# A change to a kernel

A Trainium2 kernel in raw Bass. Each change is traced through the code before it is run; then its result is given, and at the end why.

## The inputs

From the reference program:

~~~python
D_MODEL = 1024
BATCH = 1
SEQ = 256
DEPTH = 2
N_MIXERS = 2
N_EVEN = (DEPTH + 1) // 2
N_ODD = DEPTH // 2
NORM_EPS = 1e-6
RWKV_HEAD_DIM = 64
RWKV_HEADS = D_MODEL // RWKV_HEAD_DIM
LORA_DECAY = 64
LORA_AAA = 64
LORA_MV = 32
LORA_GATE = 160
LNX_EPS = 64e-5
N_SHIFT_MIX = 6
S5_GROUP = 16
S5_GROUPS = D_MODEL // S5_GROUP
S5_STATE = 64
S5_DT_MIN = 1e-3
S5_DT_MAX = 1e-1
S5_EIG_MAX = -1e-4
D_FF = 2816
N_EXPERTS = 8
TOP_K = 2
D_EXPERT = 3584
MOE_BLOCK = 256
kernel_name = 'rwkv7_s5_moe_hybrid'
~~~

The reference program's inputs, by name, type and shape:

~~~text
x: float32 [1, 256, 1024]
norm_mix: float32 [2, 1024]
norm_ffn: float32 [2, 1024]
final_norm: float32 [1024]
rwkv_mu: float32 [1, 6, 1024]
rwkv_w_rkv: float32 [1, 3, 1024, 1024]
rwkv_w0: float32 [1, 1024]
rwkv_w1: float32 [1, 1024, 64]
rwkv_w2: float32 [1, 64, 1024]
rwkv_a0: float32 [1, 1024]
rwkv_a1: float32 [1, 1024, 64]
rwkv_a2: float32 [1, 64, 1024]
rwkv_g1: float32 [1, 1024, 160]
rwkv_g2: float32 [1, 160, 1024]
rwkv_k_k: float32 [1, 1024]
rwkv_k_a: float32 [1, 1024]
rwkv_r_k: float32 [1, 16, 64]
rwkv_lnx_w: float32 [1, 1024]
rwkv_lnx_b: float32 [1, 1024]
rwkv_w_o: float32 [1, 1024, 1024]
rwkv_v0: float32 [0, 1024]
rwkv_v1: float32 [0, 1024, 32]
rwkv_v2: float32 [0, 32, 1024]
s5_lam_re: float32 [1, 64, 64]
s5_lam_im: float32 [1, 64, 64]
s5_log_step: float32 [1, 64]
s5_b_re: float32 [1, 64, 64, 16]
s5_b_im: float32 [1, 64, 64, 16]
s5_c_re: float32 [1, 64, 16, 64]
s5_c_im: float32 [1, 64, 16, 64]
s5_d: float32 [1, 1024]
s5_w_glu: float32 [1, 1024, 2048]
s5_b_glu: float32 [1, 2048]
ffn_gate: float32 [1, 1024, 2816]
ffn_up: float32 [1, 1024, 2816]
ffn_down: float32 [1, 2816, 1024]
moe_router: float32 [1, 1024, 8]
moe_gate: float32 [1, 8, 1024, 3584]
moe_up: float32 [1, 8, 1024, 3584]
moe_down: float32 [1, 8, 3584, 1024]
~~~

## The kernel

This version passes the check below. Parts that the changes do not touch are left out, as marked.

~~~python
from contextlib import ExitStack
import math
import numpy as np
import concourse.bass as bass
from concourse import mybir
F32 = mybir.dt.float32
F32R = mybir.dt.float32r
I32 = mybir.dt.int32
U32 = mybir.dt.uint32
ALU = mybir.AluOpType
ACT = mybir.ActivationFunctionType
AX_X = mybir.AxisListType.X
P = 128
D = 1024
T = 256
KC = D // P
HEADS, HD = 16, 64
FF, FE, NEXP = 2816, 3584, 8
STATES = 64
CH = 64
# ... lines 21 to 24 left out
NSQ = 16
NFFN = FF // P
NGLU = 8
T_FFN, T_GLU = NSQ, NSQ + NFFN
FM = FE // P
WIDE, NARROW = 3 * D, 2 * D
# ... lines 31 to 36 left out
C_TOK = C_IOTA + 128
C_E8 = C_TOK + 256
C_RST = C_E8 + 8
C_MAG = C_RST + 512
C_END = C_MAG + 8
# ... lines 42 to 61 left out
def build(nc, xT, prm_d, con_d, wsq, wffn, wglu, wmoe, lora1_d, lora2_d, s5p_d, s5b_d, s5c_d, rout_d, out_d):
    with ExitStack() as ctx:
        base = 16512
        usable = 229368
        def at(name, shape, dt, off_kb=None, off=None):
            o = base + (int(off_kb * 1024) if off is None else off)
            n = int(np.prod(shape[1:])) * 4
            assert o + n <= usable, (name, o, n)
            return nc.alloc_sbuf_tensor_at(name, shape, dt, offset=o)
        def sem(name):
            return ctx.enter_context(nc.semaphore(name))
        RAW = at("RAW", [P, 2, WIDE], F32, 0)
        WHI = at("WHI", [P, 2, WIDE], F32R, 24)
        WLO = at("WLO", [P, 2, WIDE], F32R, 48)
        HT = at("HT", [P, KC, T], F32, 72)
        CON = at("CON", [P, C_END], F32, 80)
# ... lines 78 to 150 left out
        RAWM = at("RAWM", [P, 2, WIDE], F32, r(0))
        XTH = at("XTH", [P, 2, D], F32R, r(24))
        XTL = at("XTL", [P, 2, D], F32R, r(32))
        XGH = at("XGH", [P, KC, P], F32R, r(40))
        XGL = at("XGL", [P, KC, P], F32R, r(44))
        MSG = at("MSG", [P, 2, P], F32, r(48))
        MHF = at("MHF", [P, 2, P], F32, r(49))
        MHH = at("MHH", [P, 2, P], F32R, r(50))
        MHL = at("MHL", [P, 2, P], F32R, r(51))
        OH = at("OH", [P, D], F32R, r(52))
        OL = at("OL", [P, D], F32R, r(56))
        SEL = at("SEL", [P, 2, P], F32R, r(60))
        SELT = at("SELT", [P, T], F32R, r(61))
        ROUT = at("ROUT", [P, KC, 8], F32, r(63))
        RT = at("RT", [P, 2, 16, 16], F32, r(64))
        POS = at("POS", [P, 2, 16], F32, r(66))
# ... lines 167 to 173 stand in the diff
        ident, ones = CON[:, C_ID:C_ID + P], CON[:, C_ONE:C_ONE + P]
        head_ones = CON[:, C_HEAD:C_HEAD + P]
# ... lines 176 to 185 left out
        def S(name):
            if name not in names:
                names[name] = sem(name)
            return names[name]
# ... lines 190 to 192 left out
            def link(ins):
                count[0] += 1
                ins.then_inc(S(name), 1)
                eng.wait_ge(S(name), start + count[0])
# ... lines 197 to 199 left out
        def _(sp):
            def load(slot, src):
                sp.dma_start(RAW[:, slot, 0:src.shape[1]], src).then_inc(S(f"w_in{slot}"), 16)
            sp.dma_start(HT[:, :, :], xT).then_inc(S("x_in"), 16)
            sp.dma_start(PRM[:, :], prm_d).then_inc(S("const_in"), 16)
            sp.dma_start(CON[:, :], con_d).then_inc(S("const_in"), 16)
            load(0, wsq[0])
            load(1, wsq[1])
            sp.dma_start(LORA1[:, :, :], lora1_d).then_inc(S("lora_in"), 16)
# ... lines 209 to 230 stand in the diff
                sp.dma_start(dst, src).then_inc(S(f"m_in{r_}"), 16)
            sp.wait_ge(S("s_prod"), 1 + 64)
            sp.wait_ge(S("s_lin"), 1 + 32)
            moe_load(0, wmoe[0])
# ... lines 235 to 271 stand in the diff
                act.activation(NT[:, :], NT[:, :], ACT.Sqrt).then_inc(S("n_std"), 1)
            act.sem_inc(S("a_used"), 2)
            act.sem_inc(S("b_used"), 2)
            act.sem_inc(S("sq_out"), 2)
            act.sem_inc(S("y_out"), 1)
# ... lines 277 to 280 left out
            def split_x(m):
                act.wait_ge(S("mixed"), 8 * (m + 1))
                if m == 2:
                    act.wait_ge(S("a_used"), 2 + 4)
                act.activation(flat(XH[:, m % 2]), flat(XT[:, :, :]), ACT.Copy).then_inc(S("x_hi"), 1)
            def project_out(m, dest):
                with act.Fori(0, 2) as i:
                    for u in range(2):
                        act.wait_ge(S("a_used"), 2 + 4 * m + 2 * i + u + 1)
# ... lines 290 to 300 left out
            act.activation(TL[64:128, :], PS[64:128, 2, 0:T], ACT.Copy).then_inc(S("lora_act"), 1)
# ... lines 302 to 311 left out
            act.wait_ge(S("kk"), 1)
# ... lines 313 to 318 stand in the diff
                act.activation(flat(WI[:, :, :]), flat(CS[:, :, :]), ACT.Exp, scale=DECAY).then_inc(S("expd"), 1)
                act.wait_ge(S("ex"), i + 1)
                act.activation(flat(WX[:, :, :]), flat(WX[:, :, :]), ACT.Exp, scale=-DECAY).then_inc(S("expd"), 1)
                for u in range(2):
                    act.wait_ge(S("t_ps"), 2 * i + u + 1)
                    for b in range(2):
                        act.activation(VB[:, u, b, :, :], PS[:, 4 * u + b, 0:384].rearrange("p (a b) -> p a b", a=3),
                                       ACT.Copy).then_inc(S("t_sb"), 1)
                for l in range(1, LEVELS):
                    for u in range(2):
                        act.wait_ge(S("y_ps"), 12 * i + 2 * l + u + 1)
                        act.activation(flat(YS[:, u]), PS[:, 4 * u + 2, :], ACT.Copy).then_inc(S("y_sb"), 1)
# ... lines 331 to 345 left out
            act.activation(flat(FH[:, :, :]), flat(T1[:, :, :]), ACT.Copy).then_inc(S("f_hi"), 1)
# ... lines 347 to 356 left out
            act.wait_ge(S("h_out"), 4)
# ... lines 358 to 372 stand in the diff
            early_hi_a(T_FFN + 1, 1, T_FFN // 2)
# ... lines 374 to 377 left out
            for u in range(2):
# ... lines 379 to 384 stand in the diff
            for n in range(2):
# ... lines 386 to 392 left out
            with act.Fori(0, KC) as i:
                act.wait_ge(S("yq_ps"), 1 + 4 * i)
                for n, (src, scale) in enumerate(((BBT[:, 0, bass.ds(i, 1), :], 1.0), (BBT[:, 1, bass.ds(i, 1), :], 1.0),
                                                  (CRE[:, bass.ds(i * P, P)], 1.0), (CRE[:, bass.ds(i * P, P)], -1.0),
                                                  (CIM[:, bass.ds(i * P, P)], -1.0))):
                    if n < 2:
                        src = src.rearrange("p a b -> p (a b)")
                    act.activation(STG[:, n, :], src, ACT.Copy, scale=scale).then_inc(S("stg"), 1)
                act.activation(USTG[:, :], HN[:, bass.ds(i, 1), :].rearrange("p a b -> p (a b)"), ACT.Copy)\
                   .then_inc(S("stg"), 1)
            act.wait_ge(S("s_y"), 1 + KC)
# ... lines 404 to 409 stand in the diff
                act.wait_ge(S("a_used"), 2 + T_GLU + 2 * i + u + 1)
# ... lines 411 to 416 left out
            for u in range(2):
# ... lines 418 to 423 stand in the diff
            act.wait_ge(S("top"), 1)
            act.activation(RT[:, :, 7, 0:1], RT[:, :, 6, 0:1], ACT.Exp).then_inc(S("gate_exp"), 1)
# ... lines 426 to 468 stand in the diff
        def _(pe):
            def three(out, w, col, xh, xl, k_count=KC, first=True, last=True):
                mm = None
                for k in range(k_count):
                    wh = WHI[:, w, col + k * P:col + (k + 1) * P]
                    wl = WLO[:, w, col + k * P:col + (k + 1) * P]
                    for n, (a, b) in enumerate(((wh, xh(k)), (wh, xl(k)), (wl, xh(k)))):
                        mm = pe.matmul(out, a, b, start=first and k == 0 and n == 0,
                                       stop=last and k == k_count - 1 and n == 2)
                return mm
# ... lines 479 to 483 left out
            pe.sem_inc(S("yq_ps"), 1)
            pe.wait_ge(S("const_in"), 32)
# ... lines 486 to 492 stand in the diff
                    mm.then_inc(S("a_used"), 1)
# ... lines 494 to 520 left out
            def head_sums(src, bank, done):
                for j in range(KC):
                    mm = pe.matmul(half(bank + j // 2, j % 2), head_ones, src[:, j, :], start=True, stop=True)
                mm.then_inc(S(done), 1)
# ... lines 525 to 530 stand in the diff
# ... lines 531 to 569 left out
                for c in range(4):
                    b, po = c // 2, c % 2 * CH
                    tok, cols = slice(po, po + CH), slice(po, po + CH)
# ... lines 573 to 628 left out
# ... lines 629 to 644 stand in the diff
                    mm = three(half(u, h), u, h * D, lambda k: FH[:, k, :], lambda k: FL[:, k, :])
                mm.then_inc(S("a_used"), 1)
            def ffn_down(t, u, first):
                pe.wait_ge(S("b_lo"), t + 1)
# ... lines 649 to 659 left out
            with pe.Fori(1, NFFN // 2) as i:
                for u in range(2):
                    ffn_gate_up(i, u, True)
# ... lines 663 to 668 stand in the diff
# ... lines 669 to 672 left out
            with pe.Fori(0, KC) as i:
# ... lines 674 to 684 left out
                def read_out(q):
                    rows, cols = slice(32 * q, 32 * q + 32), slice(32 * q, 32 * q + 32)
# ... lines 687 to 698 left out
# ... lines 699 to 707 stand in the diff
                    mm = three(half(u, h), u, h * D, lambda k: FH[:, k, :], lambda k: FL[:, k, :])
                mm.then_inc(S("a_used"), 1)
# ... lines 710 to 712 left out
            with pe.Fori(1, NGLU // 2) as i:
# ... lines 714 to 719 stand in the diff
# ... lines 720 to 736 left out
# ... lines 737 to 748 stand in the diff
                for n in range(2):
                    for m, (x, w) in enumerate(((MHH, WHI), (MHH, WLO), (MHL, WHI))):
# ... lines 751 to 815 stand in the diff
            def norm(n, gain, dest):
                dve.wait_ge(S("n_sum"), n + 1)
                ts(NT[:, :], half(7, 0), 1.0 / D, NORM_EPS, ALU.mult, ALU.add).then_inc(S("n_var"), 1)
# ... lines 819 to 823 left out
            for name in ("s_g", "s_lin", "s_y", "h_moe", "o_lo"):
                dve.sem_inc(S(name), 1)
# ... lines 826 to 828 left out
            tt(XX[:, :, :], HNP[:, :, 0:T], HNP[:, :, 1:T + 1], ALU.subtract).then_inc(S("xx"), 1)
# ... lines 830 to 854 left out
            ts(flat(T2[:, :, :]), banks4, 1e-24, None, ALU.max).then_inc(S("kk"), 1)
# ... lines 856 to 859 left out
# ... lines 860 to 865 stand in the diff
                dve.tensor_tensor_scan(flat(CS[:, :, :]), CON[:, C_RST:C_RST + 512], flat(SG[:, pair, :]), 0.0,
                                       ALU.mult, ALU.add).then_inc(S("cs"), 1)
                dve.wait_ge(S("cs"), i + 1)
                tt(flat(WX[:, :, :]), flat(CS[:, :, :]), flat(SG[:, pair, :]), ALU.subtract).then_inc(S("ex"), 1)
# ... lines 870 to 977 left out
            link(tt(q(15), q(15), q(14), ALU.subtract))
# ... lines 979 to 992 stand in the diff
            early_lo_a(T_FFN + 1, 1)
            lo_b(0, 0, RAW[:, 0, :])
# ... lines 995 to 997 left out
            for u in range(2):
                ffn_step(NFFN // 2 - 1, u, False)
# ... lines 1000 to 1005 stand in the diff
            link(tt(tiles(PT1), tiles(BRE), coef(9), ALU.mult))
            link(tt(tiles(PT2), tiles(BIM), coef(15), ALU.mult))
            tt(BBR[:, :], PT1[:, :], PT2[:, :], ALU.subtract).then_inc(S("bb"), 1)
# ... lines 1009 to 1015 left out
            with dve.Fori(0, KC) as i:
                def table(x, q_):
                    return x[:, bass.ds(4 * i + q_, 1), :].to_broadcast([P, 2, T])
                for q_ in range(4):
# ... lines 1020 to 1028 left out
                    tt(SA[:, v, 1, :], SA[:, v, 1, :], SB_[:, v, 0, :], ALU.subtract).then_inc(S("s_rot"), 1)
# ... lines 1030 to 1035 left out
                hn = HN[:, bass.ds(i, 1), :].rearrange("p a b -> p (a b)")
# ... lines 1037 to 1042 stand in the diff
                stt(FHF[:, u, :], half(u, 0), prm("glu_a", t), FSG[:, u, :], ALU.add, ALU.mult).then_inc(S("g_mul"), 1)
                if ahead:
# ... lines 1045 to 1053 left out
            for u in range(2):
# ... lines 1055 to 1060 stand in the diff
            dve.wait_ge(S("logits"), 2)
            iota8 = CON[:, C_E8:C_E8 + 8]
# ... lines 1063 to 1072 left out
            dve.memset(GCOL[:, :, :], 0.0).then_inc(S("mask"), 1)
            dve.wait_ge(S("mask"), 1)
            dve.memset(GCOL[:, :, :], 0.0).then_inc(S("top"), 1)
# ... lines 1076 to 1085 left out
            for b in range(2):
# ... lines 1087 to 1089 left out
                link(ts(POS[:, b, 8:16], POS[:, b, 0:8], -float(P), None, ALU.add))
            v = lambda n, w=8: OV[0:1, n, 0:w]
# ... lines 1092 to 1150 stand in the diff
        def _(pool):
# ... lines 1152 to 1157 left out
            pool.sem_inc(S("s_prod"), 1)
            pool.wait_ge(S("xx"), 1)
            mix(XL0, 3, 1)
# ... lines 1161 to 1166 stand in the diff
            pool.wait_ge(S("p_zero"), 2)
            with pool.Fori(0, 4) as i:
                pair = bass.ds(2 * i, 2)
                pool.wait_ge(S("y_out"), 1 + 2 * i)
                pool.wait_ge(S("expd"), 3 * i + 2)
                tt(flat(BT[:, :, :]), flat(AG[:, pair, :]), flat(WI[:, :, :]), ALU.mult).then_inc(S("hat_p"), 1)
                tt(flat(KT[:, :, :]), flat(KQ[:, pair, :]), flat(WI[:, :, :]), ALU.mult).then_inc(S("hat_p"), 1)
                pool.tensor_copy(flat(VS[:, :, :]), flat(VV[:, pair, :])).then_inc(S("hat_p"), 1)
# ... lines 1175 to 1191 left out
            pool.wait_ge(S("f_lo"), 1)
# ... lines 1193 to 1198 stand in the diff
            magic = CON[:, C_MAG:C_MAG + 1].unsqueeze(2).to_broadcast([P, 4, T])
            quarter = CON[:, C_MAG + 1:C_MAG + 2].unsqueeze(2).to_broadcast([P, 4, T])
            step = chain(pool, "table_chain")
            for i in range(8):
# ... lines 1203 to 1210 left out
                tt(COS[:, four, :], TA, TB, ALU.subtract).then_inc(S("table"), 1)
                pool.wait_ge(S("table"), i + 1)
# ... lines 1213 to 1218 stand in the diff
                    v = q % 2
                    pool.wait_ge(S("s_g"), 1 + 8 * i + 2 * q + 2)
                    pool.wait_ge(S("yq_ps"), 1 + 4 * i if q < 2 else 4 * i + q)
                    pool.wait_ge(S("trig"), 2)
# ... lines 1223 to 1228 stand in the diff
    g = {k: np.asarray(v) for k, v in inputs.items()}
    col = lambda v: v.reshape(KC, P).T
# ... lines 1231 to 1234 left out
    def columns(w):
# ... lines 1236 to 1241 stand in the diff
    lora2 = np.zeros((P, 3, D), np.float32)
# ... lines 1243 to 1252 left out
    arrays = {
        "xT": g["x"][0].T.reshape(KC, P, T).transpose(1, 0, 2),
        "prm": np.stack([col(v) for v in vectors], axis=1).reshape(P, -1),
        "con": shape_constants(),
# ... lines 1257 to 1263 stand in the diff
        "s5p": np.stack([by_state(g["s5_lam_re"][0]), by_state(g["s5_lam_im"][0]), by_state(steps)], axis=1),
# ... lines 1265 to 1276 left out
~~~

## The check

Each version is built for the chip and then run in the instruction-level simulator with its race detector on. The run must end, and the outputs must be finite and agree with the reference within bounds. A version can fail by a data race, a semaphore race, a deadlock, NaN or inf, wrong values, a read of memory that it has not written, or a refusal by the build. The simulator fills memory that was never written with NaN and refuses most reads of bytes that still belong to an earlier tile.

## Change 1, to the kernel above

~~~diff
--- before.py
+++ after.py
@@ -167,7 +167,7 @@
         GAT = at("GAT", [P, 2, 16], F32, off=r(66) * 1024 + 128)
         GSL = at("GSL", [P, 1], F32, off=r(66) * 1024 + 256)
         GCOL = at("GCOL", [P, 2, 1], F32, off=r(66) * 1024 + 384)
-        META = at("META", [1, 8], I32, off=r(66) * 1024 + 320)
+        META = at("META", [1, 24], I32, off=r(66) * 1024 + 400)
         OV = at("OV", [P, 16, 8], F32, off=r(66) * 1024 + 512)
         IDX = at("IDX", [P, 2, 8], U32, r(67))
         PS = ctx.enter_context(nc.psum_tensor("PS", [P, 8, 512], F32))
@@ -209,22 +209,35 @@
             sp.dma_start(LORA2[:, :, :], lora2_d).then_inc(S("lora_in"), 16)
             with sp.Fori(1, NSQ // 2) as i:
                 for u in range(2):
-                    sp.wait_ge(S("a_lo"), 2 * i + u - 1)
+                    sp.wait_ge(S("a_lo"), 2 * (2 * i + u - 1))
                     load(u, wsq[2 * i + u])
+            def early_out():
+                sp.wait_ge(S("out_ready"), 1)
+                sp.dma_start(out_d, HT[:, :, :]).then_inc(S("out_sent"), 16)
+                sp.wait_ge(S("out_sent"), 16)
+            if UPTO < 2:
+                return early_out()
             for u in range(2):
-                sp.wait_ge(S("a_lo"), T_FFN + u - 1)
+                sp.wait_ge(S("a_lo"), 2 * (T_FFN + u - 1))
                 load(u, wffn[u])
             with sp.Fori(1, NFFN // 2) as i:
                 for u in range(2):
                     sp.wait_ge(S("b_lo"), 2 * i + u - 1)
                     load(u, wffn[2 * i + u])
+            if UPTO < 4:
+                return early_out()
             for u in range(2):
                 sp.wait_ge(S("b_lo"), NFFN + u - 1)
                 load(u, wglu[u])
             with sp.Fori(1, NGLU // 2) as i:
                 for u in range(2):
-                    sp.wait_ge(S("a_lo"), T_GLU + 2 * i + u - 1)
+                    sp.wait_ge(S("a_lo"), 2 * (T_GLU + 2 * i + u - 1))
                     load(u, wglu[2 * i + u])
+            if UPTO < 5:
+                sp.wait_ge(S("out_ready"), 1)
+                sp.dma_start(out_d, HT[:, :, :]).then_inc(S("out_sent"), 16)
+                sp.wait_ge(S("out_sent"), 16)
+                return
             def moe_load(r_, src, wait=None):
                 slot = (r_ + 2) % 4
                 dst = RAW[:, slot, :] if slot < 2 else RAWM[:, slot - 2, :]
@@ -235,37 +248,36 @@
             moe_load(1, wmoe[1])
             sp.dma_start(ROUT[:, :, :], rout_d).then_inc(S("rout_in"), 16)
             for r_ in (2, 3):
-                sp.wait_ge(S("a_lo"), T_GLU + NGLU)
+                sp.wait_ge(S("a_lo"), 2 * (T_GLU + NGLU))
                 moe_load(r_, wmoe[r_])
-            def expert_loads(b, first, row):
+            sp.wait_ge(S("meta"), 1)
+            last_block = sp.value_load(META[0:1, 0:1], min_val=NEXP - 1, max_val=NEXP + 2)
+            def block_loads(b, first):
+                ex = sp.value_load(META[0:1, bass.ds(b + 1, 1)], min_val=0, max_val=NEXP - 1)
                 with sp.Fori(first, FM // 4) as g:
                     for r_ in range(4):
                         sp.wait_ge(S("b_lo"), NFFN + b * FM + 4 * g + r_ - 3)
-                        moe_load(r_, wmoe[row + 4 * g + r_])
-            expert_loads(0, 1, 0)
-            with sp.Fori(1, NEXP) as e:
-                expert_loads(e, 0, e * FM)
-            sp.wait_ge(S("meta"), 1)
-            n_over = sp.value_load(META[0:1, 0:1], min_val=0, max_val=3)
-            with sp.If(n_over > 0):
-                with sp.Fori(0, n_over) as k:
-                    ex = sp.value_load(META[0:1, bass.ds(k + 1, 1)], min_val=0, max_val=NEXP - 1)
-                    expert_loads(k + NEXP, 0, ex * FM)
+                        moe_load(r_, wmoe[ex * FM + 4 * g + r_])
+            block_loads(0, 1)
+            with sp.Fori(1, last_block + 1) as b:
+                block_loads(b, 0)
             sp.wait_ge(S("n_out"), 5)
             sp.dma_start(out_d, HN[:, :, :]).then_inc(S("out_sent"), 16)
             sp.wait_ge(S("out_sent"), 16)
         @block.scalar
         def _(act):
-            def hi_a(t, width, slot, src, landed, value):
-                act.wait_ge(landed, value)
-                act.wait_ge(S("a_used"), t + 1)
-                act.activation(WHI[:, slot, 0:NARROW], src[:, 0:NARROW], ACT.Copy).then_inc(S("a_hi"), 1)
+            def hi_a(t, h, slot, src, landed, value):
+                if h == 0:
+                    act.wait_ge(landed, value)
+                    act.wait_ge(S("a_used"), t + 1)
+                act.activation(WHI[:, slot, h * D:(h + 1) * D], src[:, h * D:(h + 1) * D], ACT.Copy).then_inc(S("a_hi"), 1)
             def hi_b(b, slot, src, landed, value):
                 act.wait_ge(landed, value)
                 act.wait_ge(S("b_used"), b + 1)
                 act.activation(WHI[:, slot, NARROW:WIDE], src[:, NARROW:WIDE], ACT.Copy).then_inc(S("b_hi"), 1)
-            def early_hi_a(t, u, half_t):
-                hi_a(t, NARROW, u, RAW[:, u, :], S(f"w_in{u}"), 16 * (half_t + 1))
+            def early_hi_a(t, u, half_t, halves=(0, 1)):
+                for h in halves:
+                    hi_a(t, h, u, RAW[:, u, :], S(f"w_in{u}"), 16 * (half_t + 1))
             def norm(n, sq):
                 act.activation(flat(sq[:, :, :]), flat(HT[:, :, :]), ACT.Square).then_inc(S("n_sq"), 1)
                 act.wait_ge(S("n_var"), n + 1)
@@ -313,6 +325,8 @@
             act.activation(flat(T1[:, :, :]), flat(KK[:, :, :]), ACT.Square).then_inc(S("kk_sq"), 1)
             act.wait_ge(S("kk"), 2)
             act.activation(flat(T2[:, :, :]), flat(T2[:, :, :]), ACT.Sqrt).then_inc(S("kk_norm"), 1)
+            if UPTO < 1:
+                return
             with act.Fori(0, 4) as i:
                 act.wait_ge(S("cs"), i + 1)
                 act.activation(flat(WD[:, :, :]), flat(CS[:, :, :]), ACT.Exp, scale=-DECAY).then_inc(S("expd"), 1)
@@ -358,15 +372,19 @@
             norm(1, SQB)
             act.wait_ge(S("n_out"), 2)
             act.activation(flat(FH[:, :, :]), flat(HN[:, :, :]), ACT.Copy).then_inc(S("f_hi"), 1)
+            if UPTO < 2:
+                return
             def early_hi_b(t, u, half_t):
                 hi_b(t, u, RAW[:, u, :], S(f"w_in{u}"), 16 * (T_FFN // 2 + half_t + 1))
             def ffn_step(i, u, ahead):
                 act.wait_ge(S("a_used"), 2 + T_FFN + 2 * i + u + 1)
                 act.activation(FSG[:, u, :], half(u, 0), ACT.Silu).then_inc(S("f_silu"), 1)
+                if ahead:
+                    early_hi_a(T_FFN + 2 * i + u + 2, u, T_FFN // 2 + i + 1, (0,))
                 act.wait_ge(S("f_mul"), 2 * i + u + 1)
                 act.activation(FHH[:, u, :], FHF[:, u, :], ACT.Copy).then_inc(S("f_hh"), 1)
                 if ahead:
-                    early_hi_a(T_FFN + 2 * i + u + 2, u, T_FFN // 2 + i + 1)
+                    early_hi_a(T_FFN + 2 * i + u + 2, u, T_FFN // 2 + i + 1, (1,))
                 if ahead or u == 0:
                     early_hi_b(2 * i + u + 1, 1 - u, i + u)
             early_hi_a(T_FFN, 0, T_FFN // 2)
@@ -379,6 +397,8 @@
                 ffn_step(NFFN // 2 - 1, u, False)
             act.wait_ge(S("h_out"), 5)
             norm(2, SQB)
+            if UPTO < 3:
+                return
             act.wait_ge(S("table"), 8)
             act.activation(flat(SIN[:, :, :]), flat(SIN[:, :, :]), ACT.Sin, scale=TWO_PI).then_inc(S("trig"), 1)
             act.activation(flat(COS[:, :, :]), flat(COS[:, :, :]), ACT.Sin, scale=TWO_PI).then_inc(S("trig"), 1)
@@ -404,6 +424,8 @@
             act.activation(flat(HN[:, :, :]), flat(HN[:, :, :]), ACT.Gelu_apprx_tanh).then_inc(S("gelu"), 1)
             act.wait_ge(S("gelu"), 1)
             act.activation(flat(FH[:, :, :]), flat(HN[:, :, :]), ACT.Copy).then_inc(S("f_hi"), 1)
+            if UPTO < 4:
+                return
             early_hi_a(T_GLU, 0, T_GLU // 2)
             early_hi_a(T_GLU + 1, 1, T_GLU // 2)
             def glu_step(i, u, ahead):
@@ -418,6 +440,8 @@
                 glu_step(NGLU // 2 - 1, u, False)
             act.wait_ge(S("h_out"), 5 + NGLU)
             norm(3, SQB)
+            if UPTO < 5:
+                return
             for b in range(2):
                 act.wait_ge(S("xt_ps"), b + 1)
                 act.activation(XTH[:, b, :], flat(PS[:, 2 * b:2 * b + 2, :]), ACT.Copy).then_inc(S("xt_hi"), 1)
@@ -426,43 +450,59 @@
             def moe_src(r_):
                 slot = (r_ + 2) % 4
                 return RAW[:, slot, :] if slot < 2 else RAWM[:, slot - 2, :]
-            def moe_hi_a(b, g, r_):
-                hi_a(T_GLU + NGLU + b * FM + 4 * g + r_, WIDE, r_ % 2, moe_src(r_), S(f"m_in{r_}"),
+            def moe_hi_a(b, g, r_, h):
+                hi_a(T_GLU + NGLU + b * FM + 4 * g + r_, h, r_ % 2, moe_src(r_), S(f"m_in{r_}"),
                      (b * (FM // 4) + g + 1) * 16)
             def moe_hi_b(b, g, r_):
                 hi_b(NFFN + b * FM + 4 * g + r_, r_ % 2, moe_src(r_), S(f"m_in{r_}"), (b * (FM // 4) + g + 1) * 16)
-            def step(b, g, r_, last):
+            def step(b, g, r_, ahead_a=True, ahead_b=True, between=None):
                 u = r_ % 2
                 act.wait_ge(S("a_used"), 2 + T_GLU + NGLU + b * FM + 4 * g + r_ + 1)
                 act.activation(MSG[:, u, :], PS[:, u, 0:P], ACT.Silu).then_inc(S("m_silu"), 1)
-                act.wait_ge(S("m_mul"), b * FM + 4 * g + r_ + 1)
-                act.activation(MHH[:, u, :], MHF[:, u, :], ACT.Copy).then_inc(S("m_hh"), 1)
-                if not (last and r_ >= 2):
-                    moe_hi_a(b, g + (r_ + 2) // 4, (r_ + 2) % 4)
-                if not (last and r_ == 3):
+                if ahead_a:
+                    moe_hi_a(b, g + (r_ + 2) // 4, (r_ + 2) % 4, 0)
+                if between:
+                    between()
+                act.wait_ge(S("ht_ps"), b * FM + 4 * g + r_ + 1)
+                act.activation(MHH[:, u, :], PS[:, u, T:T + P], ACT.Copy).then_inc(S("m_hh"), 1)
+                if ahead_a:
+                    moe_hi_a(b, g + (r_ + 2) // 4, (r_ + 2) % 4, 1)
+                if ahead_b:
                     moe_hi_b(b, g + (r_ + 1) // 4, (r_ + 1) % 4)
-            def expert(b):
-                moe_hi_a(b, 0, 0)
-                act.wait_ge(S("selt_ps"), b + 1)
-                act.activation(SELT[:, :], PS[:, 0, 0:T], ACT.Copy).then_inc(S("selt"), 1)
+            def gathered(b):
                 act.wait_ge(S("xg_ps"), b + 1)
                 act.activation(flat(XGH[:, :, :]), flat(PS[:, 4:6, :]), ACT.Copy).then_inc(S("xg_hi"), 1)
-                moe_hi_a(b, 0, 1)
-                moe_hi_b(b, 0, 0)
-                with act.Fori(0, FM // 4 - 1) as g:
+            def block_of_slots(b, last):
+                for r_ in (2, 3):
+                    step(b, 0, r_)
+                act.wait_ge(S("selt_ps"), b + 1)
+                act.activation(SELT[:, :], PS[:, 4, 0:T], ACT.Copy).then_inc(S("selt"), 1)
+                with act.Fori(1, FM // 4 - 1) as g:
                     for r_ in range(4):
-                        step(b, g, r_, False)
+                        step(b, g, r_)
+                g = FM // 4 - 1
                 for r_ in range(4):
-                    step(b, FM // 4 - 1, r_, True)
+                    if last:
+                        step(b, g, r_, r_ < 2, r_ < 3)
+                    else:
+                        step(b, g, r_, between=(lambda: gathered(b + 1)) if r_ == 3 else None)
                 act.wait_ge(S("b_used"), 2 + NFFN + (b + 1) * FM)
                 act.activation(OH[:, :], flat(PS[:, 2:4, :]), ACT.Copy, scale=GSL[:, 0:1]).then_inc(S("o_hi"), 1)
-            with act.Fori(0, NEXP) as e:
-                expert(e)
+                if not last:
+                    step(b + 1, 0, 0)
+                    step(b + 1, 0, 1)
+            for r_ in range(2):
+                moe_hi_a(0, 0, r_, 0)
+                moe_hi_a(0, 0, r_, 1)
+            moe_hi_b(0, 0, 0)
+            gathered(0)
+            step(0, 0, 0)
+            step(0, 0, 1)
             act.wait_ge(S("meta"), 1)
-            n_over = act.value_load(META[0:1, 0:1], min_val=0, max_val=3)
-            with act.If(n_over > 0):
-                with act.Fori(0, n_over) as k:
-                    expert(k + NEXP)
+            last_block = act.value_load(META[0:1, 0:1], min_val=NEXP - 1, max_val=NEXP + 2)
+            with act.Fori(0, last_block) as b:
+                block_of_slots(b, False)
+            block_of_slots(last_block, True)
             act.wait_ge(S("moe_end"), 1)
             norm(4, SQB)
         @block.tensor
@@ -486,7 +526,7 @@
             norm(0, XX)
             def project(m, count=4):
                 def item(t, u):
-                    pe.wait_ge(S("a_lo"), t + 1)
+                    pe.wait_ge(S("a_lo"), 2 * (t + 1))
                     pe.wait_ge(S("sq_out"), t + 1)
                     for h in range(2):
                         mm = three(half(u, h), u, h * D, lambda k: XH[:, m % 2, k, :], lambda k: XLO[:, m % 2, k, :])
@@ -525,6 +565,8 @@
             pe.wait_ge(S("kk_sq"), 1)
             pe.wait_ge(S("sig"), 8)
             head_sums(T1, 4, "kk_sum")
+            if UPTO < 1:
+                return
             pe.wait_ge(S("sig"), 16)
             with pe.Fori(0, 4) as i:
                 pe.wait_ge(S("hat"), 2 * i + 2)
@@ -629,16 +671,18 @@
             pe.wait_ge(S("f_lo"), 1)
             for t in range(12, 16):
                 u = t % 2
-                pe.wait_ge(S("a_lo"), t + 1)
+                pe.wait_ge(S("a_lo"), 2 * (t + 1))
                 if t >= 14:
                     pe.wait_ge(S("h_out"), t - 13)
                 for h in range(2):
                     mm = three(half(u, h), u, h * D, lambda k: FH[:, k, :], lambda k: FL[:, k, :])
                 mm.then_inc(S("a_used"), 1)
             norm(1, SQB)
+            if UPTO < 2:
+                return
             def ffn_gate_up(i, u, wait_bank):
                 t = 2 * i + u
-                pe.wait_ge(S("a_lo"), T_FFN + t + 1)
+                pe.wait_ge(S("a_lo"), 2 * (T_FFN + t + 1))
                 if wait_bank:
                     pe.wait_ge(S("f_mul"), t - 1)
                 for h in range(2):
@@ -663,6 +707,8 @@
                     ffn_down(2 * i + u - 1, 1 - u, False)
             ffn_down(NFFN - 1, 1, False)
             norm(2, SQB)
+            if UPTO < 3:
+                return
             for n, src in enumerate((BBR, BBI)):
                 pe.wait_ge(S("bb"), n + 1)
                 if n == 0:
@@ -699,9 +745,11 @@
                 drive(3)
                 read_out(2)
                 read_out(3)
+            if UPTO < 4:
+                return
             def glu(i, u, wait_bank):
                 t = 2 * i + u
-                pe.wait_ge(S("a_lo"), T_GLU + t + 1)
+                pe.wait_ge(S("a_lo"), 2 * (T_GLU + t + 1))
                 if wait_bank:
                     pe.wait_ge(S("g_mul"), t - 1)
                 for h in range(2):
@@ -714,6 +762,8 @@
                 for u in range(2):
                     glu(i, u, True)
             norm(3, SQB)
+            if UPTO < 5:
+                return
             pe.wait_ge(S("n_out"), 4)
             pe.wait_ge(S("rout_in"), 16)
             for b in range(2):
@@ -737,12 +787,19 @@
             pe.wait_ge(S("xt_lo"), 2)
             def gate_up(b, g, r_, wait_bank=True):
                 u = r_ % 2
-                pe.wait_ge(S("a_lo"), T_GLU + NGLU + b * FM + 4 * g + r_ + 1)
+                pe.wait_ge(S("a_lo"), 2 * (T_GLU + NGLU + b * FM + 4 * g + r_ + 1))
                 if wait_bank:
-                    pe.wait_ge(S("m_mul"), b * FM + 4 * g + r_ - 1)
-                for h in range(2):
-                    mm = three(PS[:, u, h * P:(h + 1) * P], u, h * D, lambda k: XGH[:, k, :], lambda k: XGL[:, k, :])
+                    pe.wait_ge(S("m_hl"), b * FM + 4 * g + r_ - 1)
+                for k in range(KC):
+                    w = slice(k * T, (k + 1) * T)
+                    for n, (x, y) in enumerate(((XGH, WHI), (XGH, WLO), (XGL, WHI))):
+                        mm = pe.matmul(PS[:, u, 0:T], x[:, k, :], y[:, u, w], start=k == 0 and n == 0,
+                                       stop=k == KC - 1 and n == 2)
                 mm.then_inc(S("a_used"), 1)
+            def turn(b, g, r_):
+                u = r_ % 2
+                pe.wait_ge(S("m_mul"), b * FM + 4 * g + r_ + 1)
+                pe.transpose(PS[:, u, T:T + P], MHF[:, u, :], ident).then_inc(S("ht_ps"), 1)
             def down(b, item, u, first=False, last=False):
                 pe.wait_ge(S("b_lo"), NFFN + b * FM + item + 1)
                 pe.wait_ge(S("m_hl"), b * FM + item + 1)
@@ -751,65 +808,89 @@
                         mm = pe.matmul(PS[:, 2 + n, :], x[:, u, :], w[:, u, NARROW + n * 512:NARROW + (n + 1) * 512],
                                        start=first and m == 0, stop=last and m == 2, skip_group_check=True)
                 mm.then_inc(S("b_used"), 1)
-            def expert(b):
+            def gather(b):
                 pe.wait_ge(S("sel"), 3 * b + 3)
-                pe.wait_ge(S("h_moe"), 1 + b)
-                for n in range(2):
-                    pe.transpose(PS[:, 0, n * P:(n + 1) * P], SEL[:, n, :].bitcast(F32), ident)
-                for n in range(2):
-                    mm = pe.matmul(PS[:, 1, 0:1], SEL[:, n, :].bitcast(F32), GCOL[:, n, :], start=n == 0, stop=n == 1)
-                mm.then_inc(S("selt_ps"), 1)
                 for src, bank in ((XTH, 4), (XTL, 6)):
                     for k in range(KC):
                         for n in range(2):
                             mm = pe.matmul(PS[:, bank + k // 4, k % 4 * P:(k % 4 + 1) * P], src[:, n, k * P:(k + 1) * P],
                                            SEL[:, n, :], start=n == 0, stop=n == 1)
                 mm.then_inc(S("xg_ps"), 1)
-                pe.wait_ge(S("xg_hi"), b + 1)
-                pe.wait_ge(S("xg_lo"), b + 1)
-                pe.wait_ge(S("selt"), b + 1)
-                pe.wait_ge(S("gsl"), b + 1)
-                gate_up(b, 0, 0, False)
-                gate_up(b, 0, 1, False)
+            def slots_back(b):
+                for n in range(2):
+                    pe.transpose(PS[:, 4, n * P:(n + 1) * P], SEL[:, n, :].bitcast(F32), ident)
+                for n in range(2):
+                    mm = pe.matmul(PS[:, 5, 0:1], SEL[:, n, :].bitcast(F32), GCOL[:, n, :], start=n == 0, stop=n == 1)
+                mm.then_inc(S("selt_ps"), 1)
+            def block_of_slots(b, last):
                 pe.wait_ge(S("o_lo"), 1 + b)
                 down(b, 0, 0, first=True)
+                turn(b, 0, 1)
                 for r_ in (2, 3):
                     gate_up(b, 0, r_)
                     down(b, r_ - 1, (r_ - 1) % 2)
-                with pe.Fori(1, FM // 4) as g:
+                    turn(b, 0, r_)
+                pe.wait_ge(S("h_moe"), 1 + b)
+                pe.wait_ge(S("xg_lo"), b + 1)
+                pe.wait_ge(S("xg_hi"), b + 1)
+                slots_back(b)
+                with pe.Fori(1, FM // 4 - 1) as g:
                     for r_ in range(4):
                         gate_up(b, g, r_)
                         down(b, 4 * g + r_ - 1, (r_ - 1) % 2)
-                down(b, FM - 1, 1, last=True)
+                        turn(b, g, r_)
+                g = FM // 4 - 1
+                for r_ in range(4):
+                    gate_up(b, g, r_)
+                    down(b, 4 * g + r_ - 1, (r_ - 1) % 2)
+                    if r_ == 3 and not last:
+                        pe.wait_ge(S("selt"), b + 1)
+                        pe.wait_ge(S("gsl"), b + 1)
+                        gather(b + 1)
+                    turn(b, g, r_)
+                if not last:
+                    pe.wait_ge(S("xg_hi"), b + 2)
+                    pe.wait_ge(S("xg_lo"), b + 2)
+                    down(b, FM - 1, 1, last=True)
+                    gate_up(b + 1, 0, 0)
+                    turn(b + 1, 0, 0)
+                    gate_up(b + 1, 0, 1)
+                else:
+                    down(b, FM - 1, 1, last=True)
                 pe.wait_ge(S("o_hi"), b + 1)
                 pe.wait_ge(S("o_lo"), 1 + b + 1)
                 for n in range(KC):
                     pe.matmul(half(4 + n // 2, n % 2), OH[:, n * P:(n + 1) * P], SELT[:, :], start=True, stop=False)
                     mm = pe.matmul(half(4 + n // 2, n % 2), OL[:, n * P:(n + 1) * P], SELT[:, :], start=False, stop=True)
                 mm.then_inc(S("scat_ps"), 1)
-            with pe.Fori(0, NEXP) as e:
-                expert(e)
+            gather(0)
+            pe.wait_ge(S("xg_hi"), 1)
+            pe.wait_ge(S("xg_lo"), 1)
+            gate_up(0, 0, 0, False)
+            turn(0, 0, 0)
+            gate_up(0, 0, 1, False)
             pe.wait_ge(S("meta"), 1)
-            n_over = pe.value_load(META[0:1, 0:1], min_val=0, max_val=3)
-            with pe.If(n_over > 0):
-                with pe.Fori(0, n_over) as k:
-                    expert(k + NEXP)
+            last_block = pe.value_load(META[0:1, 0:1], min_val=NEXP - 1, max_val=NEXP + 2)
+            with pe.Fori(0, last_block) as b:
+                block_of_slots(b, False)
+            block_of_slots(last_block, True)
             norm(4, SQB)
         @block.vector
         def _(dve):
             link = chain(dve, "dve_chain")
             tt, ts, stt = dve.tensor_tensor, dve.tensor_scalar, dve.scalar_tensor_tensor
             banks0, banks4 = flat(PS[:, 0:4, :]), flat(PS[:, 4:8, :])
-            def lo_a(t, width, slot, src):
-                dve.wait_ge(S("a_hi"), t + 1)
-                tt(WLO[:, slot, 0:NARROW], src[:, 0:NARROW], WHI[:, slot, 0:NARROW].bitcast(F32), ALU.subtract)\
-                    .then_inc(S("a_lo"), 1)
+            def lo_a(t, h, slot, src):
+                dve.wait_ge(S("a_hi"), 2 * t + h + 1)
+                cols = slice(h * D, (h + 1) * D)
+                tt(WLO[:, slot, cols], src[:, cols], WHI[:, slot, cols].bitcast(F32), ALU.subtract).then_inc(S("a_lo"), 1)
             def lo_b(b, slot, src):
                 dve.wait_ge(S("b_hi"), b + 1)
                 tt(WLO[:, slot, NARROW:WIDE], src[:, NARROW:WIDE], WHI[:, slot, NARROW:WIDE].bitcast(F32), ALU.subtract)\
                     .then_inc(S("b_lo"), 1)
-            def early_lo_a(t, u):
-                lo_a(t, NARROW, u, RAW[:, u, :])
+            def early_lo_a(t, u, halves=(0, 1)):
+                for h in halves:
+                    lo_a(t, h, u, RAW[:, u, :])
             def split_f(n, src):
                 dve.wait_ge(S("f_hi"), n)
                 tt(flat(FL[:, :, :]), flat(src[:, :, :]), flat(FH[:, :, :]).bitcast(F32), ALU.subtract).then_inc(S("f_lo"), 1)
@@ -860,6 +941,8 @@
             link(stt(T1[:, :, :], AG[:, :, :], -1.0, prm("k_a"), ALU.add, ALU.mult))
             link(stt(flat(KQ[:, :, :]), flat(T1[:, :, :]), 1.0, flat(KQ[:, :, :]), ALU.add, ALU.mult))
             link(tt(flat(AG[:, :, :]), flat(AG[:, :, :]), flat(KK[:, :, :]), ALU.mult))
+            if UPTO < 1:
+                return
             with dve.Fori(0, 4) as i:
                 pair = bass.ds(2 * i, 2)
                 dve.wait_ge(S("y_out"), 1 + 2 * i)
@@ -979,14 +1062,20 @@
             link(tt(q(15), q(15), q(16), ALU.mult))
             norm(1, "ffn0", HN[:, :, :])
             split_f(2, HN)
+            if UPTO < 2:
+                if UPTO >= 1:
+                    dve.sem_inc(S("out_ready"), 1)
+                return
             def ffn_step(i, u, ahead):
                 t = 2 * i + u
                 dve.wait_ge(S("f_silu"), t + 1)
                 tt(FHF[:, u, :], FSG[:, u, :], half(u, 1), ALU.mult).then_inc(S("f_mul"), 1)
+                if ahead:
+                    early_lo_a(T_FFN + t + 2, u, (0,))
                 dve.wait_ge(S("f_hh"), t + 1)
                 tt(FHL[:, u, :], FHF[:, u, :], FHH[:, u, :].bitcast(F32), ALU.subtract).then_inc(S("f_hl"), 1)
                 if ahead:
-                    early_lo_a(T_FFN + t + 2, u)
+                    early_lo_a(T_FFN + t + 2, u, (1,))
                 if ahead or u == 0:
                     lo_b(t + 1, 1 - u, RAW[:, 1 - u, :])
             early_lo_a(T_FFN, 0)
@@ -1000,6 +1089,9 @@
             dve.wait_ge(S("b_used"), 2 + NFFN)
             tt(flat(HT[:, :, :]), flat(HT[:, :, :]), banks4, ALU.add).then_inc(S("h_out"), 1)
             norm(2, "mix1", HN[:, :, :])
+            if UPTO < 3:
+                dve.sem_inc(S("out_ready"), 1)
+                return
             dve.wait_ge(S("b_in"), 32)
             tiles = lambda x: x[:, :].rearrange("p (j c) -> p j c", c=32)
             coef = lambda n: S5T[:, n, :].unsqueeze(2).to_broadcast([P, 32, 32])
@@ -1037,6 +1129,9 @@
                 stt(hn, hn, prm("s5_d", i), PS[:, 2, 0:T], ALU.mult, ALU.add).then_inc(S("s_y"), 1)
             dve.wait_ge(S("gelu"), 1)
             split_f(3, HN)
+            if UPTO < 4:
+                dve.sem_inc(S("out_ready"), 1)
+                return
             def glu_step(i, u, ahead):
                 t = 2 * i + u
                 dve.wait_ge(S("g_sig"), t + 1)
@@ -1055,6 +1150,9 @@
                 glu_step(NGLU // 2 - 1, u, False)
             dve.wait_ge(S("h_out"), 5 + NGLU)
             norm(3, "ffn1", HN[:, :, :])
+            if UPTO < 5:
+                dve.sem_inc(S("out_ready"), 1)
+                return
             for b in range(2):
                 dve.wait_ge(S("xt_hi"), b + 1)
                 tt(XTL[:, b, :], flat(PS[:, 2 * b:2 * b + 2, :]), XTH[:, b, :].bitcast(F32), ALU.subtract).then_inc(S("xt_lo"), 1)
@@ -1092,59 +1190,82 @@
             link(ts(v(0), PS[0:1, 5, 16:24], float(P), None, ALU.is_gt))
             link(dve.tensor_tensor_scan(v(1), CON[0:1, C_ONE:C_ONE + 8], v(0), 0.0, ALU.mult, ALU.add))
             link(tt(v(1), v(1), v(0), ALU.mult))
-            link(dve.tensor_reduce(v(2, 1), v(0), AX_X, ALU.add))
+            link(dve.tensor_reduce(OV[0:1, 4, 0:1], v(0), AX_X, ALU.add))
+            link(ts(OV[0:1, 4, 0:1], OV[0:1, 4, 0:1], float(NEXP - 1), None, ALU.add))
             for k in range(3):
                 link(ts(v(3), v(1), float(k + 1), None, ALU.is_equal))
                 link(tt(v(3), v(3), CON[0:1, C_E8:C_E8 + 8], ALU.mult))
-                link(dve.tensor_reduce(OV[0:1, 2, k + 1:k + 2], v(3), AX_X, ALU.add))
-            dve.tensor_copy(META[0:1, 0:4], OV[0:1, 2, 0:4]).then_inc(S("meta"), 1)
+                link(dve.tensor_reduce(OV[0:1, 2, k:k + 1], v(3), AX_X, ALU.add))
+            link(ts(OV[0:1, 2, 4:7], OV[0:1, 2, 0:3], float(NEXP), None, ALU.add))
+            link(dve.tensor_copy(META[0:1, 0:1], OV[0:1, 4, 0:1]))
+            link(dve.tensor_copy(META[0:1, 1:9], CON[0:1, C_E8:C_E8 + 8]))
+            link(dve.tensor_copy(META[0:1, 9:12], OV[0:1, 2, 0:3]))
+            link(dve.tensor_copy(META[0:1, 12:20], CON[0:1, C_E8:C_E8 + 8]))
+            dve.tensor_copy(META[0:1, 20:23], OV[0:1, 2, 4:7]).then_inc(S("meta"), 1)
             iota = CON[:, C_IOTA:C_IOTA + P]
             def moe_src(r_):
                 slot = (r_ + 2) % 4
                 return RAW[:, slot, :] if slot < 2 else RAWM[:, slot - 2, :]
-            def moe_lo_a(b, g, r_):
-                lo_a(T_GLU + NGLU + b * FM + 4 * g + r_, WIDE, r_ % 2, moe_src(r_))
-            def moe_lo_b(b, g, r_):
-                lo_b(NFFN + b * FM + 4 * g + r_, r_ % 2, moe_src(r_))
-            def step(b, g, r_, last):
+            def moe_lo_a(b, g, r_, h):
+                lo_a(T_GLU + NGLU + b * FM + 4 * g + r_, h, r_ % 2, moe_src(r_))
+            def step(b, g, r_, ahead=True, between=None):
                 u = r_ % 2
                 dve.wait_ge(S("m_silu"), b * FM + 4 * g + r_ + 1)
                 tt(MHF[:, u, :], MSG[:, u, :], PS[:, u, P:2 * P], ALU.mult).then_inc(S("m_mul"), 1)
+                if ahead:
+                    moe_lo_a(b, g + (r_ + 2) // 4, (r_ + 2) % 4, 0)
+                if between:
+                    between()
                 dve.wait_ge(S("m_hh"), b * FM + 4 * g + r_ + 1)
-                tt(MHL[:, u, :], MHF[:, u, :], MHH[:, u, :].bitcast(F32), ALU.subtract).then_inc(S("m_hl"), 1)
-                if not (last and r_ >= 2):
-                    moe_lo_a(b, g + (r_ + 2) // 4, (r_ + 2) % 4)
-                if not (last and r_ == 3):
-                    moe_lo_b(b, g + (r_ + 1) // 4, (r_ + 1) % 4)
-            def expert(b, col):
+                tt(MHL[:, u, :], PS[:, u, T:T + P], MHH[:, u, :].bitcast(F32), ALU.subtract).then_inc(S("m_hl"), 1)
+                if ahead:
+                    moe_lo_a(b, g + (r_ + 2) // 4, (r_ + 2) % 4, 1)
+            def select(b):
+                col = dve.value_load(META[0:1, bass.ds(b + 12, 1)], min_val=0, max_val=2 * NEXP - 1)
                 dve.tensor_copy(GCOL[:, :, :], GAT[:, :, bass.ds(col, 1)]).then_inc(S("sel"), 1)
                 for n in range(2):
                     ts(SEL[:, n, :], iota, POS[:, n, bass.ds(col, 1)], None, ALU.is_equal).then_inc(S("sel"), 1)
-                moe_lo_a(b, 0, 0)
-                dve.wait_ge(S("selt_ps"), b + 1)
-                dve.tensor_copy(GSL[:, :], PS[:, 1, 0:1]).then_inc(S("gsl"), 1)
+            def gathered(b):
                 dve.wait_ge(S("xg_ps"), b + 1)
                 dve.tensor_copy(flat(XGL[:, :, :]), flat(PS[:, 6:8, :])).then_inc(S("xg_lo"), 1)
-                moe_lo_a(b, 0, 1)
-                moe_lo_b(b, 0, 0)
-                with dve.Fori(0, FM // 4 - 1) as g:
+            def block_of_slots(b, last):
+                for r_ in (2, 3):
+                    step(b, 0, r_)
+                dve.wait_ge(S("selt_ps"), b + 1)
+                dve.tensor_copy(GSL[:, :], PS[:, 5, 0:1]).then_inc(S("gsl"), 1)
+                if not last:
+                    select(b + 1)
+                with dve.Fori(1, FM // 4 - 1) as g:
                     for r_ in range(4):
-                        step(b, g, r_, False)
+                        step(b, g, r_)
+                g = FM // 4 - 1
                 for r_ in range(4):
-                    step(b, FM // 4 - 1, r_, True)
+                    if last:
+                        step(b, g, r_, r_ < 2)
+                    else:
+                        step(b, g, r_, between=(lambda: gathered(b + 1)) if r_ == 3 else None)
                 dve.wait_ge(S("o_hi"), b + 1)
                 stt(OL[:, :], flat(PS[:, 2:4, :]), GSL[:, 0:1], OH[:, :].bitcast(F32), ALU.mult, ALU.subtract)\
                     .then_inc(S("o_lo"), 1)
+                if not last:
+                    step(b + 1, 0, 0)
+                    step(b + 1, 0, 1)
                 dve.wait_ge(S("scat_ps"), b + 1)
                 tt(flat(HT[:, :, :]), flat(HT[:, :, :]), banks4, ALU.add).then_inc(S("h_moe"), 1)
                 dve.wait_ge(S("h_moe"), 1 + b + 1)
-            with dve.Fori(0, NEXP) as e:
-                expert(e, e)
-            n_over = dve.value_load(META[0:1, 0:1], min_val=0, max_val=3)
-            with dve.If(n_over > 0):
-                with dve.Fori(0, n_over) as k:
-                    ex = dve.value_load(META[0:1, bass.ds(k + 1, 1)], min_val=0, max_val=NEXP - 1)
-                    expert(k + NEXP, ex + NEXP)
+            dve.wait_ge(S("meta"), 1)
+            select(0)
+            for r_ in range(2):
+                moe_lo_a(0, 0, r_, 0)
+                moe_lo_a(0, 0, r_, 1)
+            gathered(0)
+            step(0, 0, 0)
+            step(0, 0, 1)
+            dve.wait_ge(S("meta"), 1)
+            last_block = dve.value_load(META[0:1, 0:1], min_val=NEXP - 1, max_val=NEXP + 2)
+            with dve.Fori(0, last_block) as b:
+                block_of_slots(b, False)
+            block_of_slots(last_block, True)
             dve.sem_inc(S("moe_end"), 1)
             norm(4, "final", HN[:, :, :])
         @block.gpsimd
@@ -1161,6 +1282,8 @@
             mix(XL1, 4, 2)
             pool.wait_ge(S("lora_mm"), 1)
             mix(XL0, 5, 3)
+            if UPTO < 1:
+                return
             pool.wait_ge(S("a_used"), 2 + 12)
             pool.memset(P1[:, :, :], 0.0).then_inc(S("p_zero"), 1)
             pool.memset(UU[:, :, :], 0.0).then_inc(S("p_zero"), 1)
@@ -1193,6 +1316,8 @@
             pool.dma_start(S5P[:, :, :], s5p_d).then_inc(S("s5_in"), 16)
             pool.dma_start(BRE[:, :], s5b_d[0]).then_inc(S("b_in"), 16)
             pool.dma_start(BIM[:, :], s5b_d[1]).then_inc(S("b_in"), 16)
+            if UPTO < 2:
+                return
             TA, TB = CRE[:, :].rearrange("p (a t) -> p a t", a=4), CIM[:, :].rearrange("p (a t) -> p a t", a=4)
             tok = CON[:, C_TOK:C_TOK + T].unsqueeze(1).to_broadcast([P, 4, T])
             pool.wait_ge(S("p_dve"), 2)
@@ -1213,6 +1338,8 @@
             pool.wait_ge(S("table"), 8)
             pool.dma_start(CRE[:, :], s5c_d[0]).then_inc(S("c_in"), 16)
             pool.dma_start(CIM[:, :], s5c_d[1]).then_inc(S("c_in"), 16)
+            if UPTO < 3:
+                return
             pool.wait_ge(S("trig"), 2)
             with pool.Fori(0, KC) as i:
                 for q in range(4):
@@ -1223,6 +1350,21 @@
                     for x, table in ((SPC, COS), (SPS, SIN)):
                         tt(x[:, v, :, :], SGS[:, v, :, :], table[:, bass.ds(4 * i + q, 1), :].to_broadcast([P, 2, T]),
                            ALU.mult).then_inc(S("s_prod"), 1)
+            if UPTO < 5:
+                return
+            def moe_lo_b(b, g, r_):
+                slot = (r_ + 2) % 4
+                src = RAW[:, slot, :] if slot < 2 else RAWM[:, slot - 2, :]
+                pool.wait_ge(S("b_hi"), NFFN + b * FM + 4 * g + r_ + 1)
+                tt(WLO[:, r_ % 2, NARROW:WIDE], src[:, NARROW:WIDE], WHI[:, r_ % 2, NARROW:WIDE].bitcast(F32), ALU.subtract)\
+                    .then_inc(S("b_lo"), 1)
+            pool.wait_ge(S("meta"), 1)
+            last_block = pool.value_load(META[0:1, 0:1], min_val=NEXP - 1, max_val=NEXP + 2)
+            with pool.Fori(0, last_block + 1) as b:
+                with pool.Fori(0, FM // 4) as g:
+                    for r_ in range(4):
+                        moe_lo_b(b, g, r_)
+UPTO = 9
 def kernel(**inputs):
     import concourse.bacc as bacc
     from concourse.bass_utils import run_bass_kernel_spmd
@@ -1236,6 +1378,9 @@
         return w.reshape(KC, P, -1, P).transpose(2, 1, 0, 3).reshape(-1, P, KC * P)
     def ffn_items(gate, up, down):
         return np.concatenate([columns(gate), columns(up), down.reshape(-1, P, D)], axis=2)
+    def expert_items(gate, up, down):
+        pair = np.stack([columns(gate).reshape(-1, P, KC, P), columns(up).reshape(-1, P, KC, P)], axis=3)
+        return np.concatenate([pair.reshape(-1, P, 2 * D), down.reshape(-1, P, D)], axis=2)
     rkvo = np.concatenate([columns(g["rwkv_w_rkv"][0][n]) for n in range(3)] + [columns(g["rwkv_w_o"][0])])
     glu = columns(g["s5_w_glu"][0])
     lora1 = np.concatenate([g["rwkv_w1"][0], g["rwkv_a1"][0], g["rwkv_g1"][0]], axis=1)
@@ -1257,7 +1402,7 @@
         "wsq": rkvo.reshape(NSQ, 2, P, D).transpose(0, 2, 1, 3).reshape(NSQ, P, 2 * D),
         "wffn": ffn_items(g["ffn_gate"][0], g["ffn_up"][0], g["ffn_down"][0]),
         "wglu": np.concatenate([glu[:KC], glu[KC:]], axis=2),
-        "wmoe": np.concatenate([ffn_items(g["moe_gate"][0, e], g["moe_up"][0, e], g["moe_down"][0, e])
+        "wmoe": np.concatenate([expert_items(g["moe_gate"][0, e], g["moe_up"][0, e], g["moe_down"][0, e])
                                 for e in range(NEXP)]),
         "lora1": lora1.reshape(KC, P, 288).transpose(1, 0, 2),
         "lora2": lora2,
~~~

### Trace

1. Hunks in order.
   - META becomes `[1, 24]` at byte 400 of its KiB.
   - SP: `a_lo` targets are doubled, `UPTO` exits are added, and `block_loads` replaces the expert loads.
   - ACT: `hi_a` takes a half `h`, FFN and MoE steps split halves around the wait, and MHH is read from `PS[:, u, T:T + P]`.
   - PE: `a_lo` waits are doubled, gate/up run as 256-wide products, `turn` is new, and `gather` and `slots_back` are split (banks 4 to 7).
   - DVE: `lo_a` takes halves, META is filled as a table, and `select` and `gathered` are moved.
   - Pool: MoE `lo_b` moves here from DVE, incrementing `b_lo`.
   - Host: `expert_items` interleaves gate and up.

2. META space. GCOL ends at 384 + 8 = 392, META covers 400 to 496, and OV starts at 512. No overlap. Entry 0 is 7 plus the overflow count; entries 1 to 8 take C_E8, 9 to 11 the overflow experts, 12 to 19 C_E8 and 20 to 22 the overflow ids plus 8. Block 10 reads entries 11 and 22, both written, and every reader waits `meta` after the last copy.

3. `UPTO = 9` is a module name set before any build runs. Every `if UPTO <` test is false, so the exits change nothing.

4. Doubled counts. `lo_a(t, h)` waits `a_hi >= 2*t + h + 1` and adds one to `a_lo`. SP loading wsq tile 2 waits for 2, both halves of tile 0; tile 15 waits for 28, both halves of tiles 0 to 13. PE waits `2 * (t + 1)`. `hi_a` with h = 1 has no wait, but its h = 0 call precedes it on ACT with `a_used >= t + 1`. The counts agree.

5. FFN split. Can ACT block before FHH on something that needs FHH? At i = 0, u = 0 the new half belongs to tile 18. Its load waits `b_lo >= 1`, which is item 0, split before the loop. `a_used >= 19` is already met by the step's own wait. DVE issues `f_mul` before its half. No cycle.

6. Layout of the product. `pair` is (item, P, KC, 2, P), so chunk k holds 128 gate and then 128 up columns, matching `slice(k * T, (k + 1) * T)`. Output is [slot, gate | up] in 256 columns of bank u. Silu reads 0:P, the multiply reads P:2P, and `turn` gives [f, slot], which `down` needs as stationary operand.

7. Bank u under `turn`. Could the transpose meet a reader? It waits `m_mul`, which followed `m_silu`, so both readers have finished. ACT reads the transpose after `ht_ps`, DVE after `m_hh`, and the next `gate_up` on that bank waits `m_hl` of item t - 2. No accumulation is open in banks 0 or 1 at the transpose. Closed.

8. Banks 4 to 7. `slots_back(b)` waits `h_moe`, `xg_lo` and `xg_hi`; `gather(b + 1)` waits `selt` and `gsl`; the scatter waits `xg_hi` and `xg_lo` of b + 2, then `o_hi` and `o_lo`. SEL is rewritten after `selt_ps`. In the last block no engine waits `gsl` directly; `m_hl`, issued later on DVE, stands in for it. The Trainium skill's PSUM page calls that queue strict FIFO, and the unchanged FFN loads similarly let `b_lo` cover the earlier `lo_a`.

9. Deadlock around a block's end, b = 0. PE: gate_up(27), down(26), gather(1), turn(27). ACT reaches `gathered(1)` after silu(27), and DVE after `m_mul`(27); neither result blocks gather. Then down(27), `b_used` = 2 + 22 + 28 = 52, `o_hi`, `o_lo`, step(1,0,0). `turn(1,0,0)` needs `m_mul` = 29, which DVE gives after `o_lo`. ACT's step(1,0,1) needs `ht_ps` = 30, from PE's next block, whose `o_lo >= 2` is met. It moves on.

10. Raw weight slots in the MoE. Item t is read by ACT `hi_a`, DVE `lo_a`, ACT `hi_b` and now Pool `lo_b`. SP refills its slot after `sp.wait_ge(S("b_lo"), NFFN + b * FM + 4 * g + r_ - 3)` alone. Formerly `b_lo` came from DVE, behind `lo_a` on the same queue. Does Pool's `b_lo` still imply that DVE finished `lo_a` of that item?

11. Middle trip, item 10. ACT issues `hi_b`(10) in step 9, after waiting `ht_ps >= 10`. That is `turn`(9), which waited `m_mul >= 10`. DVE's multiply for item 9 follows both halves of `lo_a`(10), issued in step 8. So DVE's read precedes `b_hi`(10), Pool's `b_lo` and the refill. Item 1 has the same cover: `hi_b`(1) is in step 0 after `ht_ps >= 1`, and DVE's `m_mul`(0) follows the opening `lo_a` calls for items 0 and 1. At a block border, `hi_b` of the next item 0 is in step 27, also covered.

12. First trip, item 0. ACT runs the four opening `moe_hi_a` calls, then `moe_hi_b(0, 0, 0)`. Their waits are `m_in0` and `m_in1` (16), `a_used >= 47` and 48 (46 tiles plus the initial 2 gives 48) and `b_used >= 23` (24 present). None depends on DVE's `lo_a`(0). Pool waits `meta >= 1` and `b_hi >= 23`, subtracts, and raises `b_lo` to 23. SP waits `meta`, reads META, and in `block_loads(0, 1)` at g = 1, r_ = 0 waits `b_lo >= 22 + 4 - 3 = 23`. It then loads item 4 into slot (0 + 2) % 4 = 2, which is `RAWM[:, 0, :]`, item 0's slot.

13. DVE on that slot: after `meta` it runs `select(0)`, three small operations, then `moe_lo_a(0, 0, 0, 0)` and `moe_lo_a(0, 0, 0, 1)`, reading `RAWM[:, 0, 0:1024]` and `RAWM[:, 0, 1024:2048]`. `meta` was raised before these, so it orders nothing here. Does another edge exist? `sel` goes to PE, and through gather to `xg_ps`, after `hi_b`(0) on ACT. SP never waits `a_lo` for item 0: its last such target is `2 * (T_GLU + NGLU)` = 92, where item 0's halves would give 94. `moe_load`'s printed body shows no use of `wait`. Pool has no wait on `a_lo`. So item 4's DMA write and DVE's read of item 0 are unordered.

14. Remaining places. Pool's operands are all SBUF and so legal for it. Pool writes `WLO[:, slot, NARROW:WIDE]` only after `b_hi`, whose `b_used` wait covers PE's earlier reads. Total trips match: 28 items for each of last_block + 1 blocks.

15. Weighing. Counts, layout, banks and progress hold. The one fault is at the MoE's opening: moving `lo_b` to Pool lost the queue order that let `b_lo` stand for `lo_a`, and item 0 has no substitute. The missing edge is in every schedule, whether or not the bytes actually clash, and it is met before any output. If the DMA were always late the values would stay right, but a detector working on order should report the refill of RAWM slot 0 against DVE's read. Forecast: a data race.

Verdict before the run: it fails with a data race (chance of passing: 13 in 100).

### Result

The version was refused by the build.

~~~text
AssertionError: SBUF tensor META_144 offset=179728 not aligned to 32
  line 1418, in kernel: build(nc, *args, out)
  line 170, in build: META = at("META", [1, 24], I32, off=r(66) * 1024 + 400)
  line 70, in at: return nc.alloc_sbuf_tensor_at(name, shape, dt, offset=o)
~~~

## Trying a fix

The build refuses `META_144` because `offset=179728` is not a multiple of 32. `at` adds `base` 16512 to `r(66) * 1024 + 400`. The base is 32 * 516 and whole KiB are aligned, but 400 leaves 16. Change 1 moved META from 320 to 400; step 2 checked only overlap. One repair is an aligned start past GCOL's end at 392, with 96 bytes before OV at 512. 416 is the only one that fits there. The other printed offsets, 128, 256, 384 and 512, are aligned. Steps 10 to 13 also found an unordered refill of `RAWM[:, 0, :]`, which this refusal hides: Pool's first `b_lo` does not imply that DVE finished item 0. One Pool wait for both halves, `a_lo` 94, restores that order for every reader of `b_lo`; steps 11 and 12 cover the later items.

~~~diff
--- before.py
+++ after.py
@@ -168,5 +168,5 @@
         GSL = at("GSL", [P, 1], F32, off=r(66) * 1024 + 256)
         GCOL = at("GCOL", [P, 2, 1], F32, off=r(66) * 1024 + 384)
-        META = at("META", [1, 24], I32, off=r(66) * 1024 + 400)
+        META = at("META", [1, 24], I32, off=r(66) * 1024 + 416)
         OV = at("OV", [P, 16, 8], F32, off=r(66) * 1024 + 512)
         IDX = at("IDX", [P, 2, 8], U32, r(67))
@@ -1361,4 +1361,5 @@
             pool.wait_ge(S("meta"), 1)
             last_block = pool.value_load(META[0:1, 0:1], min_val=NEXP - 1, max_val=NEXP + 2)
+            pool.wait_ge(S("a_lo"), 2 * (T_GLU + NGLU + 1))
             with pool.Fori(0, last_block + 1) as b:
                 with pool.Fori(0, FM // 4) as g:
~~~

META now covers 416 to 512, starts on a multiple of 32 and touches neither GCOL nor OV. The Pool wait counts 2 * 47 = 94 increments, all from DVE; DVE reaches the 94th without needing any MoE `b_lo`, so no cycle arises. SP's refill of item 0's slot then follows both reads. The remaining risk is a fault that the refusal hid in left-out lines, in the register-bounded loops or in the bank hand-overs, since nothing after the allocation has run yet. Chance of passing: 77 in 100.

The patched version passed the check.

The run confirms that 416 passes the build; the patched version was not run on a chip. The patch cures the refusal. The Pool wait closes the gap of steps 10 to 13, but no run tested it alone, so it is not proven. It gives up Pool's first `moe_lo_b` overlapping DVE's split of item 0; SP could wait before `block_loads(0, 1)` instead. "steps 11 and 12 cover the later items" is false: step 12 follows item 0, and step 11 has the cover.

## Why change 1 failed

The builder's own rule decides the case: a hand-placed SBUF offset must be a multiple of the alignment asked for, here 32, and `alloc_sbuf_tensor_at` enforces it before any engine's program is built. At its old place META met the rule, 320 being 10 × 32, but 24 entries do not fit between there and GCOL. The Trainium skill's SBUF page asks for element alignment of an operand's start, 4 bytes for I32, which the refused offset meets.

On a chip. The build refuses this version, so no program exists and nothing reaches a chip.

The trace in hindsight. Step 2 is where the refusal was missed. It proved "No overlap" and closed, assuming that a free byte range is an acceptable offset. The other printed byte offsets in that KiB should have raised the alignment question.

Steps 10 to 13 forecast a race of item 4's load against DVE's read of item 0. No run shows it, since the one version without the added wait was never built. The patched version supplies the missing edge, and its pass fits the reasoning without confirming it.

Step 8 leaned on strict FIFO for GSL. The Trainium skill's VectorE page warns of a stale read between two consecutive VectorE ops with no semaphore, and says that one intervening op removes it. Here waits stand between the write of GSL and its reads (PE's on `m_hl`, ACT's on `b_used`, DVE's on `o_hi`), and the patched version keeps this order, so that close is not shown false. Step 15 is false where it says "The one fault is at the MoE's opening": META's offset was another, and it stopped the build before any run, so the forecast of a data race was wrong as the result.

To carry over. When a change moves a tensor to a hand-written SBUF offset, reduce the whole offset, base included, modulo the builder's 32 bytes as well as checking overlap.
